# A change to a kernel

A Trainium2 kernel in raw Bass. Each change is traced through the code before it is run; then its result is given, and at the end why.

## The inputs

From the reference program:

~~~python
D_MODEL = 1024
BATCH = 1
SEQ = 256
DEPTH = 2
RMS_EPS = 1e-6
ROPE_THETA = 500000.0
Q_BLOCK = 128
A_HEADS = 8
A_KV_HEADS = 2
A_HEAD_DIM = 64
A_ROT = A_HEAD_DIM // 4
IDX_HEADS = 8
IDX_DIM = 32
IDX_ROT = IDX_DIM // 4
IDX_TOPK_MAX = 256
SC_W = 512
SC_KERNEL = 3
GM_W = 512
GM_GROUPS = 4
GM_GROUP_W = GM_W // GM_GROUPS
GM_CHUNK = 128
M_DINNER = 512
M_HEAD_DIM = 64
M_HEADS = M_DINNER // M_HEAD_DIM
M_GROUPS = 2
M_STATE = 64
M_CONV = 4
M_CHUNK = 128
M_BC = M_GROUPS * M_STATE
M_XBC = M_DINNER + 2 * M_BC
N_BRANCH = 4
BRANCH_W = 512
N_EXPERTS = 16
N_EXPERT_GROUPS = 4
EXPERTS_PER_GROUP = N_EXPERTS // N_EXPERT_GROUPS
TOP_K = 2
D_FF_EXPERT = 512
A_Q = A_HEADS * A_HEAD_DIM
A_KV = A_KV_HEADS * A_HEAD_DIM
IDX_Q = IDX_HEADS * IDX_DIM
IN_SPLITS = (A_Q, A_KV, A_KV, IDX_Q, IDX_DIM, IDX_HEADS,
             SC_W, SC_W, SC_W,
             2 * GM_W,
             M_DINNER, M_XBC, M_HEADS,
             N_BRANCH * D_MODEL)
IN_COLS = sum(IN_SPLITS)
~~~

The reference program's inputs, by name, type and shape:

~~~text
x: float32 [1, 256, 1024]
c: float32 [1, 1024]
positions: int32 [1, 256]
ada_w: float32 [2, 1024, 6144]
ada_b: float32 [2, 6144]
norm1_g: float32 [2, 1024]
w_in: float32 [2, 1024, 9008]
q_norm_g: float32 [2, 64]
k_norm_g: float32 [2, 64]
sc_conv_w: float32 [2, 3, 512]
g_v_norm_g: float32 [2, 512]
g_spatial_w: float32 [2, 4, 128, 128]
g_spatial_b: float32 [2, 4, 128]
m_conv_w: float32 [2, 4, 768]
m_conv_b: float32 [2, 768]
m_dt_bias: float32 [2, 8]
m_a_log: float32 [2, 8]
m_d: float32 [2, 8]
m_norm_g: float32 [2, 512]
w_branch: float32 [2, 4, 512, 1024]
w_out: float32 [2, 1024, 1024]
norm2_g: float32 [2, 1024]
router_w: float32 [1024, 16]
router_bias: float32 [16]
exp_w_gate: float32 [2, 16, 1024, 512]
exp_w_up: float32 [2, 16, 1024, 512]
exp_w_down: float32 [2, 16, 512, 1024]
~~~

## The kernel

This version passes the check below. Parts that the changes do not touch are left out, as marked.

~~~python
import math
from contextlib import ExitStack
import numpy as np
import concourse.bass as bass
from concourse import mybir
F32 = mybir.dt.float32
F32R = mybir.dt.float32r
I32 = mybir.dt.int32
ALU = mybir.AluOpType
ACT = mybir.ActivationFunctionType
AX_X = mybir.AxisListType.X
P = 128
D_MODEL, SEQ, DEPTH = 1024, 256, 2
TT = SEQ // P
KD = D_MODEL // P
W = 512
HK = KD // 2
EPS = 1e-6
ROPE_THETA = 500000.0
AH, AG, AD, AROT = 8, 2, 64, 16
IH, ID, IROT = 8, 32, 8
TOPK = 64
SC_K, M_K = 3, 4
GG, MH, MP, MG, MN = 4, 8, 64, 2, 64
NE, EG, EPG, FF = 16, 4, 4, 512
CT = W // P
NB = 4
CQ, CK, CV, CQI, CKI, CWI = 0, 512, 640, 768, 1024, 1056
CSB, CSC, CSX, CGU, CGV, CZ, CXBC, CDT, CG = 1064, 1576, 2088, 2600, 3112, 3624, 4136, 4904, 4912
SMALL = AG * AD * 2 + ID + IH + MH
BRANCH_ORDER = (1, 2, 0, 3)
PR = {}
PROWS = 0
for _name, _n in (("norm1", KD), ("norm2", KD), ("adab", 6 * KD), ("scw", SC_K * CT), ("gvg", CT),
                  ("mcw", M_K * 6), ("mcb", 6), ("mng", CT)):
    PR[_name] = PROWS
    PROWS += _n
BIG = 1e30
FILLS = 5 + AROT // 2 + NE + 4 + 3 * EG + 1
# ... lines 40 to 46 stand in the diff
UNITS += [("o0", 0), ("o1", 0), ("o0", 1), ("o1", 1)]
MOE0 = len(UNITS)
GATE0 = UNITS.index(("g10", 0))
SC0 = UNITS.index(("scc", 0))
PER_E = 6
UNITS_L = MOE0 + NE * PER_E
# ... lines 53 to 83 left out
    LAST_IN[_n] = None
LAST_IN[GATE0 + 1] = GATE0 - 2
# ... lines 86 to 101 stand in the diff
S_JOBS += ["scT", "states", "odT0", "odT1", "mT0", "mT1", "mT2", "mT3", "h2_0", "h2_1"]
S_JOBS += [f"rows{k}" for k in range(0, KD, 2)]
V_JOBS = ["h1_2", "h1_3", "wsT"]
V_JOBS += [f"lg{t}{i}" for t in range(TT) for i in range(4)]
V_JOBS += ["acs", "ab00", "ab01", "y0", "ab10", "ab11", "yoff", "y1", "mix0", "mix1"]
CHUNKS = [4, 5, 6, 7, 8, 9, 10, 11, 0, 1, 2, 3]
GATE_CHUNKS = 6
MOE_CHUNKS = len(CHUNKS) - GATE_CHUNKS
GATE_STEPS = [(i, j) for i in BRANCH_ORDER for j in range(2)]
SUM_OF_STEP = {2: "gate10", 3: "gate11", 4: "mod67", 6: "mod89"}
for _n, (_i, _j) in enumerate(GATE_STEPS):
    V_JOBS += [f"b{_i}{_j}{t}" for t in range(TT)] + ([SUM_OF_STEP[_n]] if _n in SUM_OF_STEP else [])
# ... lines 114 to 124 stand in the diff
def bcast(ap, axis, n):
    a = ap.unsqueeze(axis)
# ... lines 127 to 129 left out
def hybrid_trunk(nc, x, c, positions, ada_w, ada_b, norm1_g, w_in, q_norm_g, k_norm_g, sc_conv_w,
# ... lines 131 to 134 left out
    with ctx:
        place = {}
        def sb(name, shape, dt=F32):
            place[name] = (nc.sbuf_base + 31) // 32 * 32
            return ctx.enter_context(nc.sbuf_tensor(name, [P] + shape, dt))
        def part_of(whole, name, word, shape, dt=F32R):
            return nc.alloc_sbuf_tensor_at(name, [P] + shape, dt, offset=place[whole] + 4 * word)
        def sem(name):
            return ctx.enter_context(nc.semaphore(name))
        bank = ctx.enter_context(nc.psum_tensor("bank", [P, 8, W], F32))
        ring = sb("ring", [RING, HK, W])
        ada_buf = sb("ada_buf", [2, 2, W])
# ... lines 147 to 151 left out
        ada_acc = sb("ada_acc", [2, W])
        ident = sb("ident", [P])
        tri = sb("tri", [P])
        late = sb("late", [P])
        future = sb("future", [SEQ])
        ones = sb("ones", [P])
        invf = sb("invf", [AROT // 2])
        prow = sb("prow", [P])
        c_raw = sb("c_raw", [KD])
        mod_sum = sb("mod_sum", [2, 2 * KD])
        pcol = sb("pcol", [P])
        cact = sb("cact", [KD])
# ... lines 164 to 173 left out
        modc = sb("modc", [2, 2, KD])
        qk_score = sb("qk_score", [HK * W])
        qk = qk_score[:, 0:TT * (AH + AG) * AD].rearrange("p (t h d) -> p t h d", t=TT, d=AD)
# ... lines 177 to 182 left out
        qiT = sb("qiT", [2, SEQ])
# ... lines 184 to 186 left out
        xbc = sb("xbc", [6, SEQ + M_K - 1])
# ... lines 188 to 197 left out
        p_flat = P_sb[:, :, :].rearrange("p h s -> p (h s)")
        M_sb = p_flat[:, 0:1024].rearrange("p (h l) -> p h l", h=MH)
        y_sb = p_flat[:, 1024:2048].rearrange("p (t d) -> p t d", t=TT)
        xdt = p_flat[:, 2048:3072].rearrange("p (t d) -> p t d", t=TT)
# ... lines 202 to 209 stand in the diff
        oT = oT_gv[:, 0:NB * CT * SEQ].rearrange("p (i m s) -> p i m s", i=NB, m=CT)
        gv = oT_gv[:, NB * CT * SEQ:].rearrange("p (t d) -> p t d", t=TT)
        ada_sums = oT_gv[:, NB * CT * SEQ + TT * W - MOE_CHUNKS * W:]
        xbc_sc = sb("xbc_sc", [6 * SEQ + TT * MG * P])
# ... lines 214 to 217 left out
        zu = sb("zu", [TT * W + CT * SEQ])
        z_sb = zu[:, 0:TT * W].rearrange("p (t d) -> p t d", t=TT)
        rt = zu[:, 0:4 * TT * (AH + AG) * AROT // 2].rearrange(
            "p (i h f) -> p i h f", i=4, f=AROT // 2)
        prevd = sb("prevd", [W])
# ... lines 223 to 228 stand in the diff
        order = sb("order", [3, EG])
        row_id = sb("row_id", [ROWS])
# ... lines 231 to 235 left out
        w_low = part_of("ring", "w_low", 0, [RING, HK, W])
# ... lines 237 to 241 left out
        mixer_high = [early_high[n % HIGHS] if n < SC0 else sc_high[(n - SC0) % 2] if n < GATE0 else
# ... lines 243 to 269 left out
        slot_loaded = [sem(f"slot_loaded{s}") for s in range(RING)]
        units_read = sem("units_read")
# ... lines 272 to 278 stand in the diff
        s_ready, s_evac = sem("s_ready"), sem("s_evac")
        v_ready, v_evac = sem("v_ready"), sem("v_evac")
        consts, x_in, pos_in, rw_in = sem("consts"), sem("x_in"), sem("pos_in"), sem("rw_in")
        prow_in, wsraw_in, rows_in, gateb_in = sem("prow_in"), sem("wsraw_in"), sem("rows_in"), sem("gateb_in")
        dve_step, CTd_ready = sem("dve_step"), sem("CTd_ready")
        angles_ready, rope_ready = sem("angles_ready"), sem("rope_ready")
        pcol_ready, cact_ready = sem("pcol_ready"), sem("cact_ready")
        ss_ready, mean_ready, rs_ready = sem("ss_ready"), sem("mean_ready"), sem("rs_ready")
        xn_ready, modc_ready = sem("xn_ready"), sem("modc_ready")
# ... lines 288 to 300 left out
        sums_ready, gate2_ready = sem("sums_ready"), sem("gate2_ready")
# ... lines 302 to 310 left out
        columns_in = sem("columns_in")
        first_half_in, piece_rounded, piece_split = sem("first_half_in"), sem("piece_rounded"), sem("piece_split")
        w_rounded, w_split, w_split_pool = sem("w_rounded"), sem("w_split"), sem("w_split_pool")
# ... lines 314 to 318 left out
        mT_rounded = sem("mT_rounded")
        scoresT_in, scoresT_ready = sem("scoresT_in"), sem("scoresT_ready")
# ... lines 321 to 327 stand in the diff
            rows = (("norm1", norm1_g[layer]), ("norm2", norm2_g[layer]), ("adab", ada_b[layer]),
                    ("scw", sc_conv_w[layer].rearrange("k n -> (k n)")), ("gvg", g_v_norm_g[layer]),
                    ("mcw", m_conv_w[layer].rearrange("k n -> (k n)")), ("mcb", m_conv_b[layer]),
                    ("mng", m_norm_g[layer]))
            for name, src in rows:
                v = src.rearrange("(r j) -> r j", j=P)
                queue.dma_start(prow[PR[name]:PR[name] + v.shape[0], :], v).then_inc(prow_in, 16)
# ... lines 335 to 345 left out
        def _(sp):
            w_in_v = w_in.rearrange("l (k p) n -> l p k n", p=P)
            w_br_v = w_branch.rearrange("l b (k p) n -> l b p k n", p=P)
            w_a_v = w_branch.rearrange("l b (g k p) n -> l b g p k n", g=AG, p=AD)
            w_out_v = w_out.rearrange("l (k p) n -> l p k n", p=P)
            wg_v = exp_w_gate.rearrange("l e (k p) n -> (l e) p k n", p=P)
# ... lines 352 to 359 stand in the diff
                         allow_slow_non_contiguous=True).then_inc(pos_in, 16)
            sp.sem_inc(units_read, RING)
# ... lines 362 to 370 stand in the diff
                    dst = ring[:, s, :, :] if dst is None else dst
                    sp.dma_start(dst, src).then_inc(slot_loaded[s], 16)
                for n, (name, h) in enumerate(UNITS):
# ... lines 374 to 381 stand in the diff
                        load(n, w_in_v[l, :, ks, CXBC + W:CXBC + W + 256], ring[:, s, :, 256:512])
                    elif name == "B":
                        load(n, w_in_v[l, :, ks, CK:CK + 256], ring[:, s, :, 0:256])
# ... lines 385 to 391 left out
                    elif name[0:2] == "b0":
                        for g in range(AG):
                            load(n, w_a_v[l, 0, g, :, :, int(name[2]) * W:int(name[2]) * W + W],
                                 ring[AD * g:AD * g + AD, s, :, :])
                    elif name[0] == "b":
# ... lines 397 to 402 stand in the diff
                if l < DEPTH - 1:
                    sp.wait_ge(pcol_ready, l + 2)
                    load_rows(sp, l + 1)
                sp.wait_ge(group_ready, l + 1)
                sp.sem_inc(unit_turn, 1)
                for e in range(NE):
# ... lines 409 to 411 left out
                    if e == 0:
                        sp.wait_ge(units_read, l * UNITS_L + MOE0 + 1)
                        sp.dma_start(ring[:, 0, 0:2, :], wg_v[this, :, 0:2, :]).then_inc(first_half_in, 16)
# ... lines 415 to 431 left out
        def _(pool):
# ... lines 433 to 465 left out
            for l in range(DEPTH):
# ... lines 467 to 478 left out
                for n in range(POOL0, POOL1):
                    cols = columns_of(n)
# ... lines 481 to 496 left out
        def _(pe):
            mm, tr = nc.tensor.matmul, nc.tensor.transpose
# ... lines 499 to 507 left out
            for l in range(DEPTH):
# ... lines 509 to 512 left out
                def begin(kind, name):
                    assert JOBS[kind][done[kind]] == name, (name, JOBS[kind][done[kind]])
                    pe.wait_ge(EVAC[kind], l * NJ[kind] + done[kind] + 1)
                    done[kind] += 1
                    return pj(name) if kind == "proj" else ps(name)
# ... lines 518 to 526 left out
                def split_unit():
                    n = done["unit"]
                    done["unit"] += 1
                    return parts(n, n % RING)
# ... lines 531 to 535 left out
                def h_early(kk):
# ... lines 537 to 539 left out
                def tok_project(out2, w, h, c0, n, hs, shared=False, tiles=range(TT), ks=range(HK)):
                    for t in tiles:
                        for k in ks:
                            last = exact_mm(out2[t], [part[:, t * P:t * P + P] for part in hs(HK * h + k)],
                                            [part[:, k, c0:c0 + n] for part in w],
                                            h == 0 and k == 0 and not (shared and t), h == 1 and k == HK - 1)
                    return last
                def chan_project(b, w, h, c0, tiles, hs):
                    for m in tiles:
                        for k in range(HK):
                            last = exact_mm(b[:, m // 2, (m % 2) * SEQ:(m % 2) * SEQ + SEQ],
                                            [part[:, k, c0 + m * P:c0 + m * P + P] for part in w], hs(HK * h + k),
                                            h == 0 and k == 0 and m % 2 == 0, h == 1 and k == HK - 1)
                    return last
                def tok_job(name, n=W, hs=h_early):
                    b = begin("proj", name)
                    for h in range(2):
                        tok_project([b[:, t, 0:n] for t in range(TT)], split_unit(), h, 0, n, hs).then_inc(units_read, 1)
                def chan_job(name):
                    b = begin("proj", name)
                    for h in range(2):
                        chan_project(b, split_unit(), h, 0, range(CT), h_early).then_inc(units_read, 1)
                def modulate_transposes(norm):
                    for q in range(4):
# ... lines 564 to 568 left out
                        last.then_inc(s_ready if q < 2 else v_ready, 1)
                def mod_columns(name, n):
                    b = begin("v", name)
                    for i in range(2):
                        pe.wait_ge(acc_ready, l * GATE_CHUNKS + n + i + 2)
                        chunk_columns(b, 4 * i, ada_acc[:, (n + i) % 2, :]).then_inc(acc_used, 1)
                def mod_row(name, n):
                    b = begin("v", name)
                    pe.wait_ge(acc_ready, l * GATE_CHUNKS + n + 2)
                    mm(b[:, :], ones[:, :], ada_acc[:, n % 2, :], start=True, stop=True).then_inc(acc_used, 1)
# ... lines 579 to 592 stand in the diff
                if l > 0:
# ... lines 594 to 619 stand in the diff
                b = begin("s", "qiT")
                for g in range(2):
# ... lines 622 to 624 left out
                last.then_inc(s_ready, 1)
# ... lines 626 to 628 left out
                last.then_inc(s_ready, 1)
                chan_project(b_xbc, split_unit(), 1, 0, range(CT), h_early).then_inc(units_read, 1)
                def dots(t, g):
                    ns = (t + 1) * P
                    for u in range(2):
                        b = begin("s", f"dot{t}{g}{u}")
                        mm(b[:, 0:2 * ns].rearrange("p (h s) -> p h s", h=2), qiT[:, g, t * P:t * P + P],
                           kiTd[:, 2 * u:2 * u + 2, 0:ns], start=True, stop=True).then_inc(s_ready, 1)
                pe.wait_ge(s_evac, l * NSJ + S_JOBS.index("kiT") + 1 + 2)
# ... lines 638 to 640 left out
                tok_project(gv_out, split_unit(), 0, 0, W, h_early).then_inc(units_read, 1)
# ... lines 642 to 705 left out
                for i in range(4):
# ... lines 707 to 722 left out
                    for u in range(2):
                        pt = PT[:, (i + 4 * u) * 3 * P:(i + 4 * u + 1) * 3 * P]
                        mm(b[:, u * SEQ:u * SEQ + SEQ], v_sb[:, 0, :], pt[:, 0:SEQ], start=(u == 0), stop=False,
                           skip_group_check=True)
# ... lines 727 to 846 left out
                for t in range(TT):
# ... lines 848 to 850 left out
                    for k in range(KD):
                        if k % HK == 0:
                            pe.wait_ge(h2_split, l * 4 + 2 * t + k // HK + 1)
                        mm(b[0:2 * NE, ts], rw_parts[:, k, :], h2_high[:, k, ts], start=k == 0, stop=False,
                           skip_group_check=True)
                        last = mm(b[0:NE, ts], rw_parts[:, k, 0:NE], h_low[:, k, ts], start=False, stop=k == KD - 1,
                                  skip_group_check=True)
# ... lines 858 to 877 left out
                for k in range(KD):
                    b = begin("sv"[k % 2], f"rows{k}")
                    for n, (part, t) in enumerate(((xn_high, 0), (xn_high, 1), (xn_low, 0), (xn_low, 1))):
                        last = mm(b[:, 0:ROWS], part[:, t, k * P:k * P + P], pick[:, t, 0:ROWS], start=n == 0, stop=n == 3,
                                  skip_group_check=True)
                    last.then_inc(v_ready if k % 2 else s_ready, 1)
                def backs():
# ... lines 885 to 894 left out
                    for r in (1, 2, 3):
                        c0 = SEQ + EPG * (r - 1)
                        for t in range(TT):
                            last = mm(b[0:STAND[r], c0:c0 + EPG], pick[:, t, ROW_AT[r]:ROW_AT[r] + STAND[r]].bitcast(F32),
                                      rk[:, 96 + EPG * t:96 + EPG * t + EPG], start=t == 0, stop=t == TT - 1,
                                      skip_group_check=True)
# ... lines 901 to 944 left out
                def pair_half(b, n, h):
                    high, low = parts(MOE0 + n + h, (n + h) % RING)
                    for k in range(HK):
                        kk = HK * h + k
                        mm(bank[:, b, :], rows_parts[:, kk, LOW2:LOW2 + 2 * LAST_N], high[:, k, :], start=kk == 0, stop=False,
                           skip_group_check=True)
# ... lines 951 to 964 left out
                def rows_down(e):
# ... lines 966 to 972 left out
                    for j in range(2):
                        u = down_unit(e) + j
                        w = parts(MOE0 + u, u % RING)
                        for k in range(CT):
                            first, final = e % EPG == 0 and k == 0, e % EPG == EPG - 1 and k == CT - 1
                            if r == EG - 1:
                                mm(bank[:, 4 + j, :], hidT_pair[:, k, :], w[0][:, k, :], start=first, stop=False,
                                   skip_group_check=True)
# ... lines 981 to 1046 left out
        def _(act):
# ... lines 1048 to 1053 left out
            for l in range(DEPTH):
                seen = {"s": 0, "proj": 0}
# ... lines 1056 to 1065 left out
                def round_first_units():
                    act.wait_ge(units_read, l * UNITS_L + MOE0 + RING)
                    act.wait_ge(first_half_in, (l + 1) * 16)
                    high = w_high[high_at(0)]
                    for k in range(HK):
                        if k == 2:
                            act.wait_ge(slot_loaded[0], l * (16 * SLOT_L[0]) + 16 * (SLOT_MIX[0] + 1))
                        A(high[:, k, :], ring[:, 0, k, :], ACT.Copy).then_inc(
# ... lines 1074 to 1076 left out
                    act.wait_ge(slot_loaded[1], l * (16 * SLOT_L[1]) + 16 * (SLOT_MIX[1] + 1))
                    high = w_high[high_at(1)]
                    A(high[:, 0:2, :], ring[:, 1, 0:2, :], ACT.Copy).then_inc(piece_rounded, 1)
                    A(high[:, 2:, :], ring[:, 1, 2:, :], ACT.Copy).then_inc(w_rounded, 1)
                def round_mixer(n, layer=l):
                    cols = columns_of(n)
                    act.wait_ge(slot_loaded[n % RING], layer * (16 * SLOT_L[n % RING]) + 16 * LANDED[n])
                    if LAST_IN[n] is not None:
                        act.wait_ge(units_read, layer * UNITS_L + LAST_IN[n] + 1 + RING)
                    A(mixer_high[n][:, :, cols], ring[:, n % RING, :, cols], ACT.Copy).then_inc(w_rounded, 1)
                def round_after(name):
                    round_mixer(ROUND_AFTER[name])
# ... lines 1089 to 1101 stand in the diff
                def copy(dst, src):
                    return A(dst, src, ACT.Copy)
# ... lines 1104 to 1114 left out
                def first_statistics():
# ... lines 1116 to 1125 left out
                    A(merged[:, 0, :], x_sb[:, 0, :], ACT.Copy, scale=st[:, 2, 2:3]).then_inc(xn_ready, 1)
# ... lines 1127 to 1131 left out
                def second_norm(t):
                    root(2, t, half_mean, l * TT + t + 1)
                    act.wait_ge(rstd_ready, (2 * l + 1) * TT + t + 1)
                    A(merged[:, t, W:], x_sb[:, t, W:], ACT.Copy, scale=st[:, 2, 2 + t:3 + t]).then_inc(xn_ready, 1)
                def first_modulate():
                    def columns(b, k0):
                        for k in range(2):
                            last = A(hT[:, k0 + k, :], b[:, k * SEQ:k * SEQ + SEQ], ACT.Identity,
                                     scale=modc[:, 0, 0, k0 + k:k0 + k + 1], bias=modc[:, 0, 1, k0 + k:k0 + k + 1])
# ... lines 1141 to 1147 stand in the diff
                    act.wait_ge(h_odd, l * 2 + 1)
# ... lines 1149 to 1154 stand in the diff
                    rounded(4)
                    act.wait_ge(h_odd, l * 2 + 2)
                    act.sem_inc(v_evac, 2)
                    rounded(6)
                def round_normed(t):
                    act.wait_ge(xn_ready, l * 6 + 4 + 2 * t)
                    A(xn_high[:, t, :], merged[:, t, :], ACT.Copy).then_inc(xn_rounded, 1)
                def second_modulate(t):
                    act.wait_ge(modc_ready, l * 2 + 2)
                    b = job("s", f"h2_{t}")
                    for k in range(HK):
                        last = A(hT[:, k, t * P:t * P + P], b[:, k * P:k * P + P], ACT.Identity,
                                 scale=modc[:, 1, 0, k:k + 1], bias=modc[:, 1, 1, k:k + 1])
                    last.then_inc(s_evac, 1)
                if l == 0:
# ... lines 1170 to 1182 stand in the diff
                round_after("C")
                b = job("proj", "B")
                o = 2 * AG * AD
                copy(qik[:, :, IH, :], b[:, :, o:o + ID])
                copy(wdt[:, :, :], b[:, :, o + ID:o + ID + IH + MH])
                copy(v_sb[:, :, :], b[:, :, AG * AD:o])
# ... lines 1189 to 1200 stand in the diff
                A(st[:, 5, 0:16], st[:, 4, 0:16], ACT.Ln, bias=1.0)
                A(st[:, 7, 0:MH], mrow[:, 1, :], ACT.Exp).then_inc(dt_log, 1)
                round_mixer(9)
# ... lines 1204 to 1206 left out
                copy(qiT[:, :, :], b[:, :].rearrange("p (g s) -> p g s", g=2)).then_inc(s_evac, 1)
# ... lines 1208 to 1210 left out
                last.then_inc(s_evac, 1)
                b = job("proj", "xbc")
                copy(xbc[:, 0:4, M_K - 1:], b[:, :, :].rearrange("p b (m s) -> p (b m) s", m=2)
                     ).then_inc(proj_evac, 1)
                round_after("xbc")
                def relu(t, g):
                    ns = (t + 1) * P
                    for u in range(2):
# ... lines 1219 to 1222 left out
                        A(scratch[:, (n % 2) * W:(n % 2) * W + 2 * ns], b[:, 0:2 * ns], ACT.Relu).then_inc(s_evac, 1)
# ... lines 1224 to 1434 left out
        def _(dve):
            V = nc.vector
            count = [0]
            def step(ins):
                count[0] += 1
                return ins.then_inc(dve_step, 1)
            def settle():
                dve.wait_ge(dve_step, count[0])
            def arrive():
                count[0] += 1
                dve.sem_inc(dve_step, 1)
            for started in (pcol_ready, layer_done, dense_used, acc_ready, hid_made):
                dve.sem_inc(started, 1)
# ... lines 1448 to 1458 left out
                    else:
                        chain(ins)
# ... lines 1461 to 1487 stand in the diff
            settle()
            for i in range(2):
# ... lines 1490 to 1509 left out
                settle()
            step(V.tensor_scalar(ang[:, 1, :, :], ang[:, 1, :, :], math.pi / 2, None, ALU.add))
# ... lines 1512 to 1519 stand in the diff
            count[0] = 0
            for l in range(DEPTH):
                seen = [0]
                def job(name):
                    assert V_JOBS[seen[0]] == name, (name, V_JOBS[seen[0]])
                    seen[0] += 1
                    if name in BY_UNIT:
                        dve.wait_ge(units_read, l * UNITS_L + BY_UNIT[name] + 1 + RING)
                    elif name in BY_CHUNK:
                        dve.wait_ge(acc_used, l * GATE_CHUNKS + BY_CHUNK[name] + 1 + 2)
                    else:
                        dve.wait_ge(v_ready, l * NVR + V_PLAIN.index(name) + 1)
                    return ps(name)
                def evacuated():
                    dve.wait_ge(v_evac, l * NVJ + seen[0] + 2)
                def split_unit(n, slot, high, cols=slice(0, W), layer=l):
                    dve.wait_ge(w_rounded, layer * UNITS_L + n + 1)
                    V.tensor_tensor(w_low[:, slot, :, cols], ring[:, slot, :, cols], high[:, :, cols], ALU.subtract
                                    ).then_inc(w_split, 1)
                def split_mixer(n, layer=l):
                    split_unit(n, n % RING, mixer_high[n], columns_of(n), layer)
# ... lines 1541 to 1544 left out
                def mean(layer):
                    dve.wait_ge(ss_ready, layer + 1)
# ... lines 1547 to 1553 left out
                def mod_cols(norm, layer):
                    a0 = (0 if norm == 1 else 3) * KD
                    step(V.tensor_tensor(modc[:, norm - 1, 1, :], mod_sum[:, norm - 1, 0:KD], col("adab", a0, KD),
                                         ALU.add))
                    step(V.tensor_tensor(modc[:, norm - 1, 0, :], mod_sum[:, norm - 1, KD:], col("adab", a0 + KD, KD),
                                         ALU.add))
                    settle()
                    V.scalar_tensor_tensor(out=modc[:, norm - 1, 0, :], in0=modc[:, norm - 1, 0, :], scalar=1.0,
                                           in1=col(f"norm{norm}", 0, KD), op0=ALU.add, op1=ALU.mult
                                           ).then_inc(modc_ready, 1)
                    dve.wait_ge(modc_ready, layer * 2 + norm)
                def first_modulate(b, k0):
                    for k in range(2):
                        last = V.tensor_scalar(hT[:, k0 + k, :], b[:, k * SEQ:k * SEQ + SEQ],
# ... lines 1568 to 1575 stand in the diff
                    V.tensor_tensor(h_low[:, ks, :], hT[:, ks, :], h_high[:, ks, :], ALU.subtract).then_inc(h_split, 1)
                def second_modulate(t, ks=range(HK)):
                    b = job(f"h2_{2 + t}") if ks[0] == 0 else ps(f"h2_{2 + t}")
                    for k in ks:
                        kk = HK + k
                        last = V.tensor_scalar(hT[:, kk, t * P:t * P + P], b[:, k * P:k * P + P],
                                               modc[:, 1, 0, kk:kk + 1], modc[:, 1, 1, kk:kk + 1],
# ... lines 1583 to 1590 stand in the diff
                    dve.wait_ge(pcol_ready, layer + 2)
# ... lines 1592 to 1622 stand in the diff
                    cos = bcast(rope[:, 1, :, 0:AROT // 2:freq_step], 2, nh)
                    tmp = [rt[:, i, 0:TT * nh, 0:half].rearrange("p (t h) f -> p t h f", t=TT) for i in range(4)]
# ... lines 1625 to 1631 left out
                    if done is None:
                        step(last)
# ... lines 1634 to 1642 stand in the diff
                dve.wait_ge(rows_in, (l + 1) * (6 * 16))
                r16 = lambda i: st[:, i, 0:16].rearrange("p (t h) -> p t h", t=TT)
                step(V.tensor_tensor(r16(6), wdt[:, :, IH:], bcast(mrow[:, 0, :], 1, TT), ALU.add))
                step(V.tensor_scalar(wdt[:, :, 0:IH], wdt[:, :, 0:IH], float(np.float32(IH ** -0.5 * ID ** -0.5)),
                                     None, ALU.mult))
                settle()
# ... lines 1649 to 1657 stand in the diff
                step(V.tensor_tensor(sq, qk2, qk2, ALU.mult))
                settle()
# ... lines 1660 to 1801 left out
                scx = pj("scx").rearrange("p b (m s) -> p (b m) s", m=2)
# ... lines 1803 to 2310 left out
~~~

## The check

Each version is built for the chip and then run in the instruction-level simulator with its race detector on. The run must end, and the outputs must be finite and agree with the reference within bounds. A version can fail by a data race, a semaphore race, a deadlock, NaN or inf, wrong values, a read of memory that it has not written, or a refusal by the build. The simulator fills memory that was never written with NaN and refuses most reads of bytes that still belong to an earlier tile.

## Change 1, to the kernel above

~~~diff
--- before.py
+++ after.py
@@ -40,7 +40,8 @@
 TAKEN = -3e38
 RING = 6
 HIGHS = 3
-UNITS = [(n, h) for n in ("C", "B", "A", "xbc", "gv", "z", "gu", "scc", "scx", "scb") for h in range(2)]
+UNITS = [(n, h) for h in range(2) for n in ("C", "B", "A")]
+UNITS += [(n, h) for n in ("xbc", "gv", "z", "gu", "scc", "scx", "scb") for h in range(2)]
 for _i in BRANCH_ORDER:
     for _j in range(2):
         UNITS += [(f"g{_i}{_j}", 0), (f"g{_i}{_j}", 1), (f"b{_i}{_j}", 0)]
@@ -86,16 +87,17 @@
 POOL0, POOL1 = 11, 14
 N_POOL = POOL1 - POOL0
 N_DVE = UNITS_L - N_POOL
-ROUND_BEFORE = {"C": 3, "B": 5, "A": 7}
-ROUND_AFTER = {"C": 4, "B": 6, "A": 8, "xbc": 10, "gu": 15}
+ROUND_AFTER = {"C": 6, "B": 7, "A_1": 8, "xbc": 10, "gu": 15}
+FIRST_K = 2 * KD
+FIRST_AT = (PROWS, SMALL + 16)
 assert MOE0 % RING == 0 and PER_E == RING and RING % HIGHS == 0
 PARTS = [3 if n == "B" else 2 if n == "C" or n[:2] == "b0" else 1 for n, _ in UNITS]
 LANDED = [sum(PARTS[m] for m in range(n % RING, n + 1, RING)) for n in range(MOE0)]
 SLOT_MIX = [sum(PARTS[m] for m in range(s, MOE0, RING)) for s in range(RING)]
 SLOT_L = [SLOT_MIX[s] + NE for s in range(RING)]
-PROJ_JOBS = ["C", "B", "A", "xbc", "gv", "z", "gu", "scc", "scx", "scb"]
+PROJ_JOBS = ["C", "B", "xbc", "gv", "z", "gu", "scc", "scx", "scb"]
 PROJ_JOBS += [f"g{i}{j}" for i in BRANCH_ORDER for j in range(2)] + ["o0", "o1"]
-S_JOBS = ["h1_0", "h1_1", "qiT", "kiT"]
+S_JOBS = ["h1_0", "h1_1", "A_0", "A_1", "qiT", "kiT"]
 S_JOBS += [f"dot{t}{g}{u}" for t in range(TT) for g in range(2) for u in range(2)] + ["qT0", "qT1", "kT"]
 S_JOBS += ["xs0", "xs1", "Bt"]
 S_JOBS += [x for i in range(4) for x in (f"PT{i}a", f"PT{i}b", f"PV{i}")]
@@ -114,11 +116,13 @@
 V_JOBS += ["h2_2", "h2_3", "router", "count", "place"] + [f"rows{k}" for k in range(1, KD, 2)] + ["back12", "back3", "pad"]
 if len(V_JOBS) % 2:
     V_JOBS.remove("pad")
-assert len(PROJ_JOBS) % 2 == 0 and len(S_JOBS) % 2 == 0 and len(V_JOBS) % 2 == 0
+assert len(S_JOBS) % 2 == 0 and len(V_JOBS) % 2 == 0
 BY_UNIT = {f"b{i}{j}1": UNITS.index((f"b{i}{j}", 0)) for i in BRANCH_ORDER for j in range(2)}
 BY_CHUNK = {"gate10": 0, "gate11": 1, "mod67": 3, "mod89": 5}
 V_PLAIN = [n for n in V_JOBS if n not in BY_UNIT and n not in BY_CHUNK and n != "pad"]
 NVR = len(V_PLAIN)
+S_PLAIN = [n for n in S_JOBS if n not in ("A_0", "A_1")]
+NSR = len(S_PLAIN)
 NPJ, NSJ, NVJ = len(PROJ_JOBS), len(S_JOBS), len(V_JOBS)
 MOD_CHUNKS = 6 * D_MODEL // W
 ADA_0 = 4
@@ -202,8 +206,6 @@
         PT = sb("PT", [AH * 3 * P + 8])
         ada_place = [ada_buf[:, 0, :, :], ada_buf[:, 1, :, :]] + [
             PT[:, i * 2 * W:(i + 1) * 2 * W].rearrange("p (k n) -> p k n", k=2) for i in range(2)]
-        first_w = [ring[:, s, :, :].rearrange("p k n -> p (k n)") for s in range(RING)]
-        first_w += [ada_buf[:, :, :, :].rearrange("p i k n -> p (i k n)"), PT[:, 0:ADA_0 * W]]
         cx = xbc[:, :, :].rearrange("p m s -> p (m s)")[:, 0:CT * (SEQ + 2)].rearrange("p (m s) -> p m s", m=CT)
         scb = PT[:, CT * (2 * SEQ + 2):CT * (3 * SEQ + 2)].rearrange("p (m s) -> p m s", m=CT)
         oT_gv = sb("oT_gv", [NB * CT * SEQ + TT * W])
@@ -223,6 +225,13 @@
         scT = xbc_sc[:, 6 * SEQ:].rearrange("p (c g s) -> p c g s", c=TT, g=MG)
         uT = zu[:, TT * W:].rearrange("p (m s) -> p m s", m=CT)
         gsig = [qT.rearrange("p i s -> p (i s)").rearrange("p (t n) -> p t n", t=TT), gv]
+        in_two = lambda a: a.rearrange("p (i n) -> p i n", i=2)
+        first_w = [in_two(PT[:, 0:2 * W]), in_two(PT[:, 2 * W:4 * W]), ada_buf[:, 0, :, :], ada_buf[:, 1, :, :],
+                   in_two(zu[:, 0:2 * W]), in_two(zu[:, 2 * W:4 * W]),
+                   in_two(xbc_sc[:, 0:2 * W]), in_two(xbc_sc[:, 2 * W:4 * W])]
+        first_w += [ring[:, s, 2 * i:2 * i + 2, :] for s in range(3, RING) for i in range(2)]
+        first_w += [in_two(p_flat[:, 2 * W * i:2 * W * i + 2 * W]) for i in range(2)]
+        first_sums = [in_two(ada_sums[:, (MOE_CHUNKS - 2) * W:]), ada_acc[:, :, :]]
         rt1 = sb("rt1", [7, TT, NE])
         comb = sb("comb", [TT, NE])
         rank = sb("rank", [NE])
@@ -272,7 +281,8 @@
         unit_turn = sem("unit_turn")
         ada_loaded = [sem(f"ada_loaded{s}") for s in range(4)]
         ada_freed = sem("ada_freed")
-        first_loaded, first_used = [sem(f"first_loaded{k}") for k in range(KD)], sem("first_used")
+        first_loaded, first_used = [sem(f"first_loaded{i}") for i in range(FIRST_K)], sem("first_used")
+        half_modc = sem("half_modc")
         c_in = sem("c_in")
         acc_ready, acc_used = sem("acc_ready"), sem("acc_used")
         proj_evac = sem("proj_evac")
@@ -321,7 +331,6 @@
         o_rounded, o_split = sem("o_rounded"), sem("o_split")
         h_rounded, h_split = sem("h_rounded"), sem("h_split")
         h_even, h_odd, first_columns = sem("h_even"), sem("h_odd"), sem("first_columns")
-        start_rounded, start_split = sem("start_rounded"), sem("start_split")
         hid_made, hid_rounded = sem("hid_made"), sem("hid_rounded")
         layer_done, stored = sem("layer_done"), sem("stored")
         def load_rows(queue, layer):
@@ -352,8 +361,10 @@
             wu_v = exp_w_up.rearrange("l e (k p) n -> (l e) p k n", p=P)
             wd_v = exp_w_down.rearrange("l e (k p) n -> (l e) p k n", p=P)
             start = {"A": CQ, "xbc": CXBC, "gv": CGV, "z": CZ, "gu": CGU, "scc": CSC, "scx": CSX, "scb": CSB}
-            def load_first(k):
-                sp.dma_start(first_w[k], ada_w[0, k * P:k * P + P, 0:ADA_0 * W]).then_inc(first_loaded[k], 16)
+            def load_first(i):
+                h, k = i // KD, i % KD
+                src = ada_w[0, k * P:k * P + P, 0:ADA_0 * W].rearrange("p (i j n) -> p i j n", i=2, j=2)
+                sp.dma_start(first_w[i], src[:, :, h, :]).then_inc(first_loaded[i], 16)
             sp.dma_start(c_raw[:, :], c[0].rearrange("(k p) -> p k", p=P),
                          allow_slow_non_contiguous=True).then_inc(c_in, 16)
             sp.dma_start(pos_i[:, :], positions[0].rearrange("(t p) -> p t", p=P),
@@ -362,9 +373,7 @@
             for k in range(3):
                 load_first(k)
             sp.dma_start(x_sb[:, :, :], x[0].rearrange("(t p) d -> p t d", p=P)).then_inc(x_in, 16)
-            for k in range(3, KD):
-                load_first(k)
-            load_rows(sp, 0)
+            load_first(3)
             for l in range(DEPTH):
                 def load(n, src, dst=None):
                     s = n % RING
@@ -374,8 +383,8 @@
                     s = n % RING
                     ks = slice(HK * h, HK * h + HK)
                     sp.wait_ge(units_read, l * UNITS_L + n + 1)
-                    if l == 0 and n < RING:
-                        sp.wait_ge(first_used, n + 1)
+                    if l == 0 and 3 <= n < RING:
+                        sp.wait_ge(first_used, KD + 2 * (n - 2))
                     sp.sem_inc(unit_turn, 1)
                     if name == "C":
                         load(n, w_in_v[l, :, ks, CQI:CQI + 256], ring[:, s, :, 0:256])
@@ -397,6 +406,16 @@
                         load(n, w_br_v[l, int(name[1]), :, :, int(name[2]) * W:int(name[2]) * W + W])
                     else:
                         load(n, w_out_v[l, :, ks, int(name[1]) * W:int(name[1]) * W + W])
+                    if l == 0 and n == 0:
+                        load_rows(sp, 0)
+                        for i in range(4, KD):
+                            load_first(i)
+                    if l == 0 and n == 1:
+                        for i in range(KD, KD + 4):
+                            load_first(i)
+                    if l == 0 and n == 2:
+                        for i in range(KD + 4, FIRST_K):
+                            load_first(i)
                 def half(n, src):
                     sp.wait_ge(units_read, l * UNITS_L + MOE0 + n + 1)
                     load(n % RING, src)
@@ -579,14 +598,25 @@
                 def layer_columns(layer):
                     pe.wait_ge(prow_in, (layer + 1) * (8 * 16))
                     tr(bank[:, 3, 0:PROWS], prow[0:PROWS, :], ident[0:PROWS, 0:PROWS])
-                    if layer > 0:
-                        pe.wait_ge(sums_ready, layer + 1)
+                    pe.wait_ge(sums_ready, layer + 1)
                     for n in range(ADA_0):
-                        if layer == 0 and n % 2 == 0:
-                            pe.wait_ge(first_columns, n // 2 + 1)
                         c0 = (MOE_CHUNKS - ADA_0 + n) * W
                         last = chunk_columns(bank[:, 3, :], PROWS + 4 * n, ada_sums[:, c0:c0 + W])
                     last.then_inc(columns_in, 1)
+                def half_columns(h):
+                    if h == 0:
+                        pe.wait_ge(prow_in, 8 * 16)
+                        tr(bank[:, 3, 0:PROWS], prow[0:PROWS, :], ident[0:PROWS, 0:PROWS])
+                    for i in range(2):
+                        pe.wait_ge(first_columns, 2 * h + i + 1)
+                        for q in range(4):
+                            c = FIRST_AT[h] + 4 * i + q
+                            last = mm(bank[:, 3, c:c + 1], first_sums[h][:, i, q * P:q * P + P], ones[:, 0:1],
+                                      start=h == 0, stop=True, skip_group_check=h == 1)
+                    last.then_inc(columns_in, 1)
+                def busy_beside(n):
+                    for _ in range(n):
+                        mm(bank[:, 3, W - P:], ident[:, :], future[:, 0:P], start=False, stop=True, skip_group_check=True)
                 def busy(n):
                     for _ in range(n):
                         mm(bank[:, 2, 0:SEQ], ident[:, :], future[:, :], start=True, stop=True)
@@ -594,26 +624,38 @@
                     busy(6)
                     pe.wait_ge(x_tile, l * 4)
                 else:
-                    pe.wait_ge(first_used, 5)
+                    pe.wait_ge(first_used, 6)
                     busy(4)
                 pe.wait_ge(xn_ready, l * 6 + 2)
                 modulate_transposes(1)
                 if l == 0:
-                    layer_columns(0)
+                    half_columns(0)
                     busy(5)
                     pe.wait_ge(pcol_ready, 2)
                 else:
                     busy(2)
-                b = begin("proj", "C")
-                for h in range(2):
+                b_c, b_b = begin("proj", "C"), begin("proj", "B")
+                def c_half(h):
                     w = split_unit()
                     for k in (0, 2):
                         pe.wait_ge(h_split, l * 4 + 2 * h + k // 2 + 1)
-                        tok_project([b[:, 0, t * 256:t * 256 + 256] for t in range(TT)], w, h, 0, 256, h_early, True,
+                        tok_project([b_c[:, 0, t * 256:t * 256 + 256] for t in range(TT)], w, h, 0, 256, h_early, True,
                                     ks=range(k, k + 2))
-                    chan_project(b[:, 1:2, :], w, h, 256, range(2), h_early).then_inc(units_read, 1)
-                tok_job("B", SMALL)
-                tok_job("A")
+                    chan_project(b_c[:, 1:2, :], w, h, 256, range(2), h_early).then_inc(units_read, 1)
+                def b_half(h):
+                    tok_project([b_b[:, t, 0:SMALL] for t in range(TT)], split_unit(), h, 0, SMALL, h_early
+                                ).then_inc(units_read, 1)
+                c_half(0)
+                b_half(0)
+                b_a = [begin("s", f"A_{t}") for t in range(TT)]
+                tok_project(b_a, split_unit(), 0, 0, W, h_early).then_inc(units_read, 1)
+                if l == 0:
+                    busy_beside(8)
+                    half_columns(1)
+                    busy_beside(8)
+                c_half(1)
+                b_half(1)
+                tok_project(b_a, split_unit(), 1, 0, W, h_early).then_inc(units_read, 1)
                 b_xbc = begin("proj", "xbc")
                 chan_project(b_xbc, split_unit(), 0, 0, range(CT), h_early).then_inc(units_read, 1)
                 pe.wait_ge(idx_rope, l + 1)
@@ -1089,13 +1131,13 @@
                 def round_branch(i):
                     A(o_high[:, :, :], oT[:, i, :, :], ACT.Copy).then_inc(o_rounded, 1)
                 def job(kind, name):
-                    if name in ROUND_BEFORE:
-                        round_mixer(ROUND_BEFORE[name])
                     jobs = S_JOBS if kind == "s" else PROJ_JOBS
                     assert jobs[seen[kind]] == name, (name, jobs[seen[kind]])
                     seen[kind] += 1
-                    if kind == "s":
-                        act.wait_ge(s_ready, l * NSJ + seen[kind])
+                    if name in ("A_0", "A_1"):
+                        act.wait_ge(units_read, l * UNITS_L + UNITS.index(("A", 1)) + 1 + RING)
+                    elif kind == "s":
+                        act.wait_ge(s_ready, l * NSR + S_PLAIN.index(name) + 1)
                     else:
                         act.wait_ge(units_read, l * UNITS_L + UNITS.index((name, 1)) + 1 + RING)
                     return ps(name) if kind == "s" else pj(name)
@@ -1141,7 +1183,10 @@
                         last.then_inc(h_even, 1)
                     def rounded(k0):
                         A(h_high[:, k0:k0 + 2, :], hT[:, k0:k0 + 2, :], ACT.Copy).then_inc(h_rounded, 1)
-                    act.wait_ge(modc_ready, l * 2 + 1)
+                    if l == 0:
+                        act.wait_ge(half_modc, 1)
+                    else:
+                        act.wait_ge(modc_ready, l * 2 + 1)
                     columns(job("s", "h1_0"), 0)
                     act.wait_ge(h_even, l * 2 + 1)
                     rounded(0)
@@ -1149,6 +1194,10 @@
                     act.sem_inc(s_evac, 2)
                     seen["s"] += 1
                     rounded(2)
+                    if l == 0:
+                        round_mixer(1)
+                        round_mixer(2)
+                        act.wait_ge(modc_ready, 1)
                     act.wait_ge(v_ready, l * NVR + V_PLAIN.index("h1_2") + 1)
                     columns(ps("h1_2"), 4)
                     act.wait_ge(h_even, l * 2 + 2)
@@ -1170,13 +1219,13 @@
                     table(ACT.Sqrt, 0)
                 first_statistics()
                 if l == 0:
-                    act.wait_ge(slot_loaded[0], 16 * LANDED[0])
-                    for k in (0, 2):
-                        A(mixer_high[0][:, k:k + 2, :], ring[:, 0, k:k + 2, :], ACT.Copy).then_inc(
-                            w_rounded if k else start_rounded, 1)
+                    round_mixer(0)
                 first_modulate()
-                round_mixer(1)
-                round_mixer(2)
+                if l > 0:
+                    round_mixer(1)
+                    round_mixer(2)
+                for n in range(3, 6):
+                    round_mixer(n)
                 b = job("proj", "C")
                 copy(qik[:, :, 0:IH, :], b[:, 0, :].rearrange("p (t h d) -> p t h d", t=TT, d=ID))
                 copy(xbc[:, 4:6, M_K - 1:], b[:, 1, :].rearrange("p (m s) -> p m s", m=2)).then_inc(proj_evac, 1)
@@ -1189,12 +1238,11 @@
                 copy(qk[:, :, AH:AH + 2, :], b[:, :, 0:AG * AD].rearrange("p t (g d) -> p t g d", g=AG)
                      ).then_inc(proj_evac, 1)
                 round_after("B")
-                b = job("proj", "A")
                 for t in range(TT):
-                    last = copy(qk[:, t, 0:AH, :].rearrange("p (i g) d -> p i g d", g=AG),
-                                b[:, t, :].rearrange("p (g i d) -> p i g d", g=AG, i=4))
-                last.then_inc(proj_evac, 1)
-                round_after("A")
+                    b = job("s", f"A_{t}")
+                    copy(qk[:, t, 0:AH, :].rearrange("p (i g) d -> p i g d", g=AG),
+                         b.rearrange("p (g i d) -> p i g d", g=AG, i=4)).then_inc(s_evac, 1)
+                round_after("A_1")
                 act.wait_ge(dt_abs, l + 1)
                 A(st[:, 4, 0:16], st[:, 3, 0:16], ACT.Exp, scale=-1.0).then_inc(dt_exp, 1)
                 act.wait_ge(dt_exp, l + 1)
@@ -1461,27 +1509,27 @@
             def chain(ins):
                 step(ins)
                 settle()
-            def weigh_first(k):
-                acc = ada_sums[:, (MOE_CHUNKS - ADA_0) * W:]
-                dve.wait_ge(first_loaded[k], 16)
+            def weigh_first(i):
+                h, k = i // KD, i % KD
+                dve.wait_ge(first_loaded[i], 16)
+                if i == 0:
+                    dve.wait_ge(cact_ready, 1)
+                else:
+                    dve.wait_ge(first_used, i)
                 if k == 0:
-                    dve.wait_ge(cact_ready, 1)
-                    V.tensor_scalar(acc, first_w[0], cact[:, 0:1], None, ALU.mult).then_inc(first_used, 1)
+                    V.tensor_scalar(first_sums[h], first_w[i], cact[:, 0:1], None, ALU.mult).then_inc(first_used, 1)
+                elif k < KD - 1:
+                    V.scalar_tensor_tensor(out=first_sums[h], in0=first_w[i], scalar=cact[:, k:k + 1],
+                                           in1=first_sums[h], op0=ALU.mult, op1=ALU.add).then_inc(first_used, 1)
                 else:
-                    dve.wait_ge(first_used, k)
-                    V.scalar_tensor_tensor(out=acc, in0=first_w[k], scalar=cact[:, k:k + 1], in1=acc,
-                                           op0=ALU.mult, op1=ALU.add).then_inc(first_used, 1)
-            def weigh_last():
-                acc = ada_sums[:, (MOE_CHUNKS - ADA_0) * W:]
-                dve.wait_ge(first_loaded[KD - 1], 16)
-                dve.wait_ge(first_used, KD - 1)
-                for h in range(2):
-                    cols = slice(h * 2 * W, (h + 1) * 2 * W)
-                    V.scalar_tensor_tensor(out=acc[:, cols], in0=first_w[KD - 1][:, cols], scalar=cact[:, KD - 1:KD],
-                                           in1=acc[:, cols], op0=ALU.mult, op1=ALU.add).then_inc(first_columns, 1)
-                dve.wait_ge(first_columns, 2)
-                dve.sem_inc(first_used, 1)
-                dve.sem_inc(sums_ready, 1)
+                    for j in range(2):
+                        V.scalar_tensor_tensor(out=first_sums[h][:, j, :], in0=first_w[i][:, j, :],
+                                               scalar=cact[:, k:k + 1], in1=first_sums[h][:, j, :], op0=ALU.mult,
+                                               op1=ALU.add).then_inc(first_columns, 1)
+                    dve.wait_ge(first_columns, 2 * h + 2)
+                    dve.sem_inc(first_used, 1)
+                    if h == 1:
+                        dve.sem_inc(sums_ready, 1)
             dve.wait_ge(pos_in, 16)
             dve.wait_ge(consts, 5 + AROT // 2)
             step(V.tensor_copy(pos_f[:, :], pos_i[:, :]))
@@ -1512,8 +1560,8 @@
             settle()
             V.tensor_scalar(ang[:, :, :, :], ang[:, :, :, :], 3.1415925, -3.1415925, ALU.min, ALU.max
                             ).then_inc(angles_ready, 1)
-            for k in range(KD - 3):
-                weigh_first(k)
+            for i in range(3):
+                weigh_first(i)
             dve.wait_ge(consts, FILLS + 4)
             dve.wait_ge(rope_ready, 1)
             dve.sem_clear(dve_step)
@@ -1568,8 +1616,6 @@
                                                modc[:, 0, 0, k0 + k:k0 + k + 1], modc[:, 0, 1, k0 + k:k0 + k + 1],
                                                ALU.mult, ALU.add)
                     last.then_inc(h_odd, 1)
-                def split_start(ks):
-                    return V.tensor_tensor(w_low[:, 0, ks, :], ring[:, 0, ks, :], mixer_high[0][:, ks, :], ALU.subtract)
                 def split_first(q):
                     dve.wait_ge(h_rounded, l * 4 + q + 1)
                     ks = slice(2 * q, 2 * q + 2)
@@ -1583,8 +1629,22 @@
                                                ALU.mult, ALU.add)
                     if ks[-1] == HK - 1:
                         last.then_inc(v_evac, 1)
+                def take_half(h):
+                    dve.wait_ge(columns_in, h + 1)
+                    ks, ks2 = slice(4 * h, 4 * h + 4), slice(KD + 4 * h, KD + 4 * h + 4)
+                    sums = bank[:, 3, FIRST_AT[h]:FIRST_AT[h] + 8]
+                    if h == 0:
+                        V.tensor_copy(pcol[:, 0:PROWS], bank[:, 3, 0:PROWS]).then_inc(pcol_ready, 1)
+                        dve.wait_ge(pcol_ready, 2)
+                    step(V.tensor_tensor(modc[:, 0, 0, ks], sums[:, 4:8], pcol[:, PR["adab"] + KD + 4 * h:][:, 0:4], ALU.add))
+                    step(V.tensor_tensor(modc[:, 0, 1, ks], sums[:, 0:4], pcol[:, PR["adab"] + 4 * h:][:, 0:4], ALU.add))
+                    settle()
+                    V.scalar_tensor_tensor(out=modc[:, 0, 0, ks], in0=modc[:, 0, 0, ks], scalar=1.0,
+                                           in1=pcol[:, PR["norm1"] + 4 * h:][:, 0:4], op0=ALU.add, op1=ALU.mult
+                                           ).then_inc(modc_ready if h else half_modc, 1)
+                    dve.wait_ge(modc_ready if h else half_modc, 1)
                 def take_columns(layer):
-                    dve.wait_ge(columns_in, layer + 1)
+                    dve.wait_ge(columns_in, layer + 2)
                     step(V.tensor_copy(mod_sum[:, 0, :], bank[:, 3, PROWS:PROWS + 2 * KD]))
                     V.tensor_copy(pcol[:, 0:PROWS], bank[:, 3, 0:PROWS]).then_inc(pcol_ready, 1)
                     settle()
@@ -1592,31 +1652,38 @@
                     mod_cols(1, layer)
                 if l == 0:
                     mean(0)
-                    weigh_first(KD - 3)
+                    weigh_first(3)
                 rstd(1, 0)
                 rstd(1, 1)
                 V.tensor_scalar(merged[:, 1, :], x_sb[:, 1, :], st[:, 2, 3:4], None, ALU.mult).then_inc(xn_ready, 1)
                 if l == 0:
-                    weigh_first(KD - 2)
-                    weigh_last()
-                    dve.wait_ge(start_rounded, 1)
-                    split_start(slice(0, 2)).then_inc(start_split, 1)
-                    take_columns(0)
-                dve.wait_ge(s_ready, l * NSJ + S_JOBS.index("h1_1") + 1)
+                    weigh_first(4)
+                    weigh_first(5)
+                    split_mixer(0)
+                    weigh_first(6)
+                    weigh_first(7)
+                    take_half(0)
+                dve.wait_ge(s_ready, l * NSR + S_PLAIN.index("h1_1") + 1)
                 first_modulate(ps("h1_1"), 2)
-                if l == 0:
-                    dve.wait_ge(w_rounded, 1)
-                    split_start(slice(2, HK)).then_inc(start_split, 1)
-                    dve.wait_ge(start_split, 2)
-                    dve.sem_inc(w_split, 1)
                 split_first(0)
                 split_first(1)
+                if l == 0:
+                    weigh_first(KD)
+                    weigh_first(KD + 1)
+                    split_mixer(1)
+                    weigh_first(KD + 2)
+                    weigh_first(KD + 3)
+                    split_mixer(2)
+                    for i in range(KD + 4, FIRST_K):
+                        weigh_first(i)
+                    take_half(1)
                 seen[0] += 1
                 first_modulate(job("h1_3"), 6)
                 split_first(2)
                 split_first(3)
-                split_mixer(1)
-                split_mixer(2)
+                if l > 0:
+                    split_mixer(1)
+                    split_mixer(2)
                 def rotate(v, nh, half, freq_step, done):
                     x1, x2 = v[:, :, :, 0:half], v[:, :, :, half:2 * half]
                     sin = bcast(rope[:, 0, :, 0:AROT // 2:freq_step], 2, nh)
@@ -1634,9 +1701,8 @@
                         settle()
                     else:
                         last.then_inc(done, 1)
-                split_mixer(3)
-                split_mixer(4)
-                split_mixer(5)
+                for n in range(3, 7):
+                    split_mixer(n)
                 dve.wait_ge(proj_evac, l * NPJ + 2 + 2)
                 rotate(qik[:, :, :, :], IH + 1, IROT // 2, 2, None)
                 V.tensor_copy(kirep[:, :, :, :], bcast(qik[:, :, IH, :], 2, 4)).then_inc(idx_rope, 1)
@@ -1649,9 +1715,8 @@
                 step(V.tensor_scalar(st[:, 3, 0:16], st[:, 6, 0:16], -1.0, None, ALU.mult))
                 settle()
                 V.tensor_tensor(st[:, 3, 0:16], st[:, 3, 0:16], st[:, 6, 0:16], ALU.max).then_inc(dt_abs, 1)
-                split_mixer(6)
                 split_mixer(7)
-                dve.wait_ge(proj_evac, l * NPJ + 3 + 2)
+                dve.wait_ge(s_evac, l * NSJ + S_JOBS.index("A_1") + 1 + 2)
                 NQ = TT * (AH + AG)
                 qk2 = qk[:, :, :, :].rearrange("p t h d -> p (t h) d")
                 sq = scratch[:, 0:NQ * AD].rearrange("p (h d) -> p h d", d=AD)
~~~

### Trace

1. Hunks in order.
- UNITS: order becomes C0, B0, A0, C1, B1, A1, then xbc onward from unit 6.
- Schedules: ROUND_BEFORE is gone and ROUND_AFTER is re-indexed. FIRST_K = 16. FIRST_AT = (PROWS, SMALL+16).
- Jobs: "A" leaves PROJ_JOBS, and A_0 and A_1 enter S_JOBS. S_PLAIN and NSR are new, and the evenness assert on PROJ_JOBS goes.
- `first_w`: 16 pieces in PT, ada_buf, zu, xbc_sc, ring slots 3 to 5 and p_flat. `first_sums` is the tail of ada_sums, plus ada_acc.
- Semaphores: 16 first_loaded and a new half_modc. start_rounded and start_split are removed.
- SP: split loads, with `first_used` waits for ring units 3 to 5.
- PE: half_columns and busy_beside (both in bank 3), then interleaved C, B and A halves.
- ACT: job waits, first_modulate, and rounds 0 to 5.
- DVE: weigh_first, take_half, split order, and the wait for A_1.

2. Source slices. `rearrange("p (i j n) -> p i j n", i=2, j=2)` over 2048 columns gives n = 512, and `src[:, :, h, :]` is shift chunk h plus scale chunk h. half_columns puts i=0 (shift) at offsets 0 to 3 and i=1 (scale) at 4 to 7. take_half adds `sums[:, 4:8]` to adab + KD + 4h and `sums[:, 0:4]` to adab + 4h. These agree. modc columns 0 to 3 feed h1_0 and h1_1, and columns 4 to 7 feed h1_2 and h1_3. ACT waits `half_modc` for the first and `modc_ready, 1` before the second. Values are right.

3. Do ring slots 3 to 5 get overwritten too soon? Pieces 8, 9 are in slot 3, 10, 11 in slot 4, and 12, 13 in slot 5. Each weigh_first(i) brings first_used to i+1; for k=7 the `sem_inc` follows a wait on both halves in first_columns. Unit 3 waits 8+2=10, unit 4 waits 12, unit 5 waits 14. All pieces are issued by n=2, before the n=3 wait, so SP cannot block its own producer. zu and xbc_sc hold 2048 words each, exactly four chunks of 512. PT holds 3080. These fit.

4. Can the start deadlock? DVE weighs 0 to 2, then 3, emits xn_ready, weighs 4 and 5 (first_used = 6, which PE awaits), then split_mixer(0), which needs w_rounded 1 from ACT after first_statistics. After take_half(0), ACT modulates columns 0 and 1 and rounds 0 and 2, then round_mixer(1) and (2). DVE's split_mixer(1) and (2) need exactly those. PE runs units 0, 1 and 2, then half_columns(1) waits first_columns 3 and 4, which need only DMAs and the DVE. take_half(1) waits columns_in 2. No cycle.

5. Middle of the schedule. ACT rounds 3, 4 and 5 need units 0, 1 and 2 read if high buffers recur every three (the LAST_IN lines are mostly left out). PE has read them without needing rounds 3 to 5. Round 6 after C waits for unit 3, round 7 after B for unit 4, and round 8 after A_1 for unit 5. DVE splits 3 to 6 before proj_evac for B's copy, and ACT issues 6 straight after C's evacuation, so this closes. `split_mixer(7)` comes after dt_abs, whose consumer on ACT follows round 7 and A_1.

6. Job counts. A_0 and A_1 are s jobs 2 and 3. PE waits s_evac 3 and 4, and the initial 2 plus the evacuations of h1_0 and h1_1 meet them. No s_ready increment comes for A, and ACT waits units_read of index 5 plus 1 plus 6 instead. The others use NSR and S_PLAIN. DVE waits `s_evac` for A_1; the copies of A_0 and A_1 each increment it. Other direct waits on s_ready, if any, stand in lines left out.

7. NPJ = 9+8+2 = 19 is odd. If the pair is picked by index parity, o1 (18) and the next layer's C (0) share a pair. C's wait of 20 shows only 18 evacuations beyond the initial 2. But layer 1 starts from normalised x, which follows the MoE output and the o1 evacuation, and PE waits `xn_ready` and h_split first. On the printed lines this closes by dependency.

8. Bank 3, numbers. PROWS = 8+8+48+12+4+24+6+4 = 114. Half 0 sits at 114 to 121. SMALL = 256+32+8+8 = 304, so half 1 sits at 320 to 327, and busy_beside writes 384 to 511. With B as the second projection job its pair is banks 2 and 3, columns 0 to 303, if pairs run from bank 0 (pj is left out). Does half 1 destroy B's open sum? It uses `start=h == 0`, which is False, so it clears no bits. b_half(0)'s start cleared the whole bank's bits (the Trainium skill's PSUM page), so columns 320 to 327 are overwritten, each once. B's later halves have h == 1 and no start. Values stay right.

9. Is half 0 read before B writes bank 3? take_half(0) copies pcol, then `step(...)`, `step(...)`, `settle()` finish both reads of sums. PE's b_half(0) is behind c_half(0), which waits h_split up to 2, incremented by the DVE afterwards. Between them stands only `busy(5)`, in bank 2. Ordered.

10. The same test for half 1. PE issues `busy_beside(8)`, then `half_columns(1)` ending in `last.then_inc(columns_in, 1)`, then another `busy_beside(8)`: eight `mm(bank[:, 3, W - P:], ...)` with no wait in front. DVE's take_half(1) does `dve.wait_ge(columns_in, h + 1)` and at once reads `bank[:, 3, 320:328]` in two tensor_tensor instructions. Both follow the same increment. Does anything order the eight writes against the two reads? PE's next wait, in c_half(1), is h_split 3, and it comes after the eight matmuls. DVE waits on nothing that the fillers signal, since they have no then_inc. So TensorE writes bank 3 on all partitions while VectorE reads bank 3 on all partitions. The columns are disjoint, but the Trainium skill's PSUM page says that a collision is by bank × quadrant, disjoint columns included. It raises PSUM_COLLISION, and the rule is to guard by bank. The earlier `busy` kept to bank 2 while DVE read bank 3; this filler does not.

11. The first busy_beside(8) is harmless: DVE's reads of half 0 are complete and take_half(1) cannot start before columns_in 2. ada_acc as first_sums[1] is written by DVE and read by PE before columns_in 2. DVE waits that count before going on, so later reuse by DVE is ordered. Each new tensor_tensor has one PSUM input, which is legal.

12. Weighing. Arithmetic, counts and buffer reuse hold on the printed lines. The one fault is the unordered PE write and DVE read of bank 3 after half_columns(1), in layer 0. It lies on every schedule, because both sides follow the same increment and nothing orders the one against the other. The forecast is a PSUM bank conflict. The remaining doubt is whether the detector judges by bank or by bytes, since by bytes the columns are disjoint and the version would pass.

Verdict before the run: it fails with a data race (chance of passing: 32 in 100).

### Result

The version failed with a data race.

~~~text
PsumBankConflict: PSUM bank conflict (core 0): DVE READ(bank) and the earlier PE WRITE(bank) both use PSUM bank 3, partitions 0-31, and nothing orders them: the earlier instruction is PE instruction #154 and engine DVE is only synchronized with PE instructions through #146.
Prior Instruction I-1818 :  PE Matmult out=[dt.float32@bank_set+1920:[[4096, 128], [1, 128]]] in=[dt.float32@future_set:[[256, 128], [1, 128]], dt.float32@ident_set:[[128, 128], [1, 128]]] start_tensor_calc=False stop_tensor_calc=True tile_size=(128, 128) tile_position=(0, 0) 
Current Instruction I-11396 : DVE TensorTensor wait:S[columns_in]>=2 out=[dt.float32@modc_set+4:[[32, 128], [1, 4]]] in=[dt.float32@bank_set+1860:[[4096, 128], [1, 4]], dt.float32@pcol_set+28:[[128, 128], [1, 4]]] op=AluOpType.add  update:S[dve_step]++1
~~~

## Trying a fix

Step 10 found this: PE Matmult I-1818, a filler of the second `busy_beside(8)`, writes `bank`+1920, bank 3, while DVE TensorTensor I-11396 reads `bank`+1860 after `columns_in`>=2. The fillers need a bank that DVE is not reading; bank 2 keeps them beside B's other sum.

~~~diff
--- before.py
+++ after.py
@@ -617,5 +617,5 @@
                 def busy_beside(n):
                     for _ in range(n):
-                        mm(bank[:, 3, W - P:], ident[:, :], future[:, 0:P], start=False, stop=True, skip_group_check=True)
+                        mm(bank[:, 2, W - P:], ident[:, :], future[:, 0:P], start=False, stop=True, skip_group_check=True)
                 def busy(n):
                     for _ in range(n):
~~~

No filler now touches bank 3; PE's next write there follows h_split 3, after `take_half(1)`. B's first tile likely holds columns 0 to 303 of bank 2, so columns 384 to 511 with `start=False` leave its sum and bits alone, and ACT reads it only after unit B1. Counts do not change. The risk is a second fault hidden behind this one, perhaps in left-out waits that the odd NPJ or the new first_w places affect. Chance of passing: 72 in 100.

The patched version passed the check.

The patched version passed, so with the fillers in bank 2 no further fault showed in the simulator; it was not run on a chip. The patch cures the fault: the fillers leave the bank that `take_half(1)` reads, with no wait added and no part of the change given up. That B's first sum lies in bank 2, columns 0 to 303, was a guess at the left-out `pj`. The pass fits it without proving it.

## Why change 1 failed

The rule that decides the case is on the Trainium skill's PSUM page: TensorE and VectorE may not be in one bank × quadrant at once, even at disjoint columns. Before the change, `busy(5)` after `layer_columns(0)` wrote only bank 2 while the DVE read bank 3.

A chip would be exposed too: the page reports an error status and wrong data for overlapping accesses at disjoint columns. Whether these short reads overlap a filler is a matter of timing.

The trace in hindsight. Step 10 decided it, and the last of the eight fillers is the one named: 154 − 146 = 8. Step 11 also holds: the first `busy_beside(8)` lies before #146, so it is ordered. Step 4 says too little where it lets `first_columns` 3 and 4 need only DMAs and the DVE: on the DVE they come after `split_mixer(1)` and `split_mixer(2)`, which wait for ACT's rounds. Those rounds do not wait for `half_columns(1)`, so its "No cycle" stands. The closing doubt of step 12, whether the detector judges by bank or by bytes, is settled: by bank, since the message says that both use PSUM bank 3, partitions 0-31, though the columns are disjoint. Steps 5, 7 and 8 rested partly on left-out lines (`LAST_IN`, `pj`), and step 10's "PE's next wait" passes over `split_unit()`, whose `parts` is left out. The patched version has the same odd NPJ of 19, and the check did not object to it.

To carry over. When filler matmuls are placed after the matmul that signals a reader, check that they share no PSUM bank × quadrant with the released engine's reads or writes unless something orders the two, since disjoint columns of one bank × quadrant still collide.
